# A change to a kernel

A Trainium2 kernel in Tile. Each change is traced through the code before it is run; then its result is given, and at the end why.

## The inputs

From the reference program:

~~~python
D_MODEL = 1024
BATCH = 1
SEQ = 512
DEPTH = 2
EPS = 1e-6
DA_HEADS = 8
DA_QK_DIM = 64
DA_V_DIM = 2 * DA_QK_DIM
DA_WIDTH = DA_HEADS * DA_V_DIM
Q_BLOCK = 128
ML_HEADS = 4
ML_QK_DIM = 128
ML_V_DIM = 256
ML_WIDTH = ML_HEADS * ML_V_DIM
ML_CHUNK = 128
CONV_WIDTH = 4
SG_GROUPS = 8
SG_CHUNK = 128
SG_WIDTH = 2 * D_MODEL
SG_GROUP_DIM = SG_WIDTH // SG_GROUPS
EVEN_SIZES = (
    DA_HEADS * 2 * DA_QK_DIM,
    DA_HEADS * 2 * DA_QK_DIM,
    DA_WIDTH,
    DA_WIDTH,
    2 * ML_HEADS * ML_QK_DIM,
    ML_WIDTH,
    ML_HEADS,
    ML_HEADS,
    ML_WIDTH,
    ML_WIDTH,
)
EVEN_IN = sum(EVEN_SIZES)
ODD_SIZES = (SG_WIDTH, SG_WIDTH, SG_WIDTH)
ODD_IN = sum(ODD_SIZES)
DEPTH_2 = 1
N_META = 16
CONV_WIDTH_2 = 3
D_CONV = D_MODEL
CONV_GROUPS = 16
SB_HEAD_DIM = 64
SB_HEADS = 16
D_ATTN = SB_HEADS * SB_HEAD_DIM
N_BRANCH = 2
D_IN = 3 * D_CONV + 3 * D_ATTN + N_BRANCH * D_MODEL
D_FF = 2816
RMS_EPS = 1e-6
_drawn_inputs = setup_inputs
def setup_inputs(seed=0):
    out = dict(first_inputs(seed))
    for name, value in second_inputs(seed + 1).items():
        if name != "x":
            out[name + "_2"] = value
    return out
def setup_inputs(seed=0):
    import zlib
    import numpy as np
    out = dict(_drawn_inputs(seed))
    spreads = {}
    factors = {'l0_b_igate': 64.0,
     'l0_conv_b': 3.16,
     'l0_lambda_q2': 5.565,
     'l0_lambda_k2': 27.493,
     'b_gate_2': 8.0,
     'l0_lambda_q1': 64.0,
     'l0_lambda_k1': 64.0}
    for name, (base, spread) in spreads.items():
        noise = np.random.default_rng([zlib.crc32(name.encode()), seed]).standard_normal(out[name].shape)
        drawn = base * np.exp(spread * noise) if base else spread * noise
        out[name] = __import__('jax').numpy.asarray(drawn.astype(out[name].dtype))
    for name, factor in factors.items():
        out[name] = (out[name] * factor).astype(out[name].dtype)
    return out
~~~

## The kernel

This version passes the check below. Parts that the changes do not touch are left out, as marked.

~~~python
from contextlib import ExitStack
import concourse.bass as bass
import concourse.tile as tile
from concourse import mybir
from concourse._compat import with_exitstack
F32 = mybir.dt.float32
F32R = mybir.dt.float32r
BF16 = mybir.dt.bfloat16
AF = mybir.ActivationFunctionType
ALU = mybir.AluOpType
AX = mybir.AxisListType
PSUM = bass.MemoryType.PSUM
EPS = 1e-6
MARK = lambda n: None
NEG = -1.0e30
SET_LN_EXP = 6
SET_GELU = 11
SET_SIGMOID = 2
NBANK = {"mm": 3, "at": 5}
D = 1024
S = 512
KT = 8
META = 16
L2 = 528
Q0 = 12
NQ = 516
HQ = 258
FF = 2816
@with_exitstack
def kernel_body(ctx: ExitStack, tc: tile.TileContext, a, out):
    nc = tc.nc
    V, A, G, T = nc.vector, nc.scalar, nc.gpsimd, nc.tensor
    pp = ctx.enter_context(tc.tile_pool(name="pp", bufs=1, space=PSUM))
    dr = ctx.enter_context(tc.tile_pool(name="dr", bufs=1, space=bass.MemoryType.DRAM))
    const = ctx.enter_context(tc.tile_pool(name="const", bufs=1))
    xsp = ctx.enter_context(tc.tile_pool(name="xsp", bufs=18))
    wrp = ctx.enter_context(tc.tile_pool(name="wrp", bufs=3))
    wsp = ctx.enter_context(tc.tile_pool(name="wsp", bufs=3))
    nrm = ctx.enter_context(tc.tile_pool(name="nrm", bufs=1))
    def load_set(set_id):
        ins = mybir.InstLoadActFuncSet(
            name=nc.get_next_instruction_name(), act_func_set_id=set_id,
            engine=mybir.EngineType.Activation, ins=[], outs=[])
        tc.keep_in_program_order(A.add_instruction(ins))
    def pst(tag, n=512, name="ps"):
        return pp.tile([128, n], F32, tag=tag, name=name, bufs=NBANK[tag])
    def split(src, hi, lo):
        A.copy(hi, src)
        V.tensor_tensor(lo, src, hi.bitcast(F32), op=ALU.subtract)
    def split_scaled(src, sc, hi, lo):
        A.activation(hi, src, AF.Copy, scale=sc)
        V.scalar_tensor_tensor(lo, src, sc, hi.bitcast(F32), op0=ALU.mult, op1=ALU.subtract)
    def load_w(w, k0, nk, c0, ncol):
        raw = wrp.tile([128, nk, ncol], F32, tag="wraw", name="wraw")
        nc.sync.dma_start(raw, w[k0 * 128:(k0 + nk) * 128, c0:c0 + ncol].rearrange("(k p) c -> p k c", p=128))
        return raw
    def split_w(raw, pool=None, tag=""):
        pool = pool or wsp
        sh = list(raw.shape)
        hi = pool.tile(sh, F32R, tag="whi" + tag, name="whi")
        lo = pool.tile(sh, F32R, tag="wlo" + tag, name="wlo")
        split(raw, hi, lo)
        return hi, lo
    def mm3(ps, ah, al, bh, bl, first, last, **kw):
        T.matmul(ps, lhsT=ah, rhs=bh, start=first, stop=False, **kw)
        T.matmul(ps, lhsT=ah, rhs=bl, start=False, stop=False, **kw)
        T.matmul(ps, lhsT=al, rhs=bh, start=False, stop=last, **kw)
    def w_cols(w, c0, n):
        for c in range(c0, c0 + n, 128):
            yield split_w(load_w(w, 0, KT, c, 128))
    def proj(wt, xs, c0, n):
        ps = pst("mm", n)
        wh, wl = wt
        for k in range(KT):
            mm3(ps, wh[:, k, :], wl[:, k, :], xs[k][0][:, c0:c0 + n], xs[k][1][:, c0:c0 + n], k == 0, k == KT - 1)
        return ps
    def ctile(shape, dt=F32, name="c"):
        return const.tile(shape, dt, tag=name, name=name)
    MARK('init')
    load_set(SET_LN_EXP)
    ones = ctile([128, 128], name="ones")
    G.memset(ones, 1.0)
    ident = ctile([128, 128], name="ident")
    G.affine_select(ident, ones, pattern=[[1, 128]], compare_op=ALU.is_equal, fill=0.0, base=0, channel_multiplier=-1)
    identb = ctile([128, 128], BF16, name="identb")
    A.copy(identb, ident)
    epsc = ctile([128, 1], name="epsc")
    G.memset(epsc, EPS)
    onesr = ctile([128, 128], F32R, name="onesr")
    A.copy(onesr, ones)
    def mask(name, n, base, cm, step, op, fill):
        m = ctile([128, n], BF16, name=name)
        with tc.tile_pool(name="scr_" + name, bufs=1) as scr:
            f = scr.tile([128, n], F32, name="f")
            G.memset(f, 0.0)
            G.affine_select(f, f, pattern=[[step, n]], compare_op=op, fill=fill, base=base, channel_multiplier=cm)
            A.copy(m, f)
        return m
    m_qs = mask("m_qs", 128, 0, 1, -1, ALU.is_ge, NEG)
    m_sq = mask("m_sq", 128, 0, 1, -1, ALU.is_gt, NEG)
    m_mt = mask("m_mt", META, Q0, 1, -1, ALU.is_gt, NEG)
# ... lines 102 to 109 left out
    def pv(name, i):
        c = col0[name] + i
        return pcol[:, c:c + 1]
    hd = dr.tile([KT, 128, L2], F32, name="hd")
    h = [None] * KT
    def new_h(pool):
        for i in range(KT):
            h[i] = pool.tile([128, L2], F32, tag=f"h{i}", name=f"h{i}")
    def load_h(pool, c0, n):
        new_h(pool)
        for i in range(KT):
            G.dma_start(h[i][:, c0:c0 + n], hd[i][:, c0:c0 + n])
    def save_h(i, c0, n):
        G.dma_start(hd[i][:, c0:c0 + n], h[i][:, c0:c0 + n])
    def new_xs():
        return (xsp.tile([128, L2], F32R, tag="xs", name="xh"), xsp.tile([128, L2], F32R, tag="xs", name="xl"))
    def make_xs(i, gname, c0, n, st):
        xh, xl = new_xs()
        hs = h[i][:, c0:c0 + n]
        split_scaled(hs, pv(gname, i), xh[:, :n], xl[:, :n])
        if i == 0:
            st["acc"] = nrm.tile([128, L2], F32, tag="acc", name="acc")
            G.tensor_tensor(st["acc"][:, :n], hs, hs, op=ALU.mult)
        else:
            sq = nrm.tile([128, L2], F32, tag="sq", name="sq", bufs=2)
            A.activation(sq[:, :n], hs, AF.Square)
            G.tensor_tensor(st["acc"][:, :n], st["acc"][:, :n], sq[:, :n], op=ALU.add)
        return xh, xl
    def rsqrt_rows(ps, dst, width):
        A.activation(dst, ps, AF.Ln, scale=1.0 / width, bias=epsc[:, 0:1])
        A.activation(dst, dst, AF.Exp, scale=-0.5)
    def stats_bc(acc, n, width):
        r = nrm.tile([128, L2], F32, tag="rbc", name="rbc")
        step = n if n <= 512 else n // 2
        for o in range(0, n, step):
            ps = pst("at", step, "ps_st")
            T.matmul(ps, lhsT=ones, rhs=acc[:, o:o + step], start=True, stop=True)
            rsqrt_rows(ps, r[:, o:o + step], width)
        return r
    def stats_tok(acc, width):
        ps = pst("at", 4, "ps_rt")
        for t in range(4):
            T.matmul(ps[:, t:t + 1], lhsT=acc[:, t * 128:(t + 1) * 128], rhs=ones[:, 0:1], start=True, stop=True)
        r = nrm.tile([128, 4], F32, tag="rtok", name="rtok")
        rsqrt_rows(ps, r, width)
        return r
    def sigmoid_exp(d, pool, tag, bufs, n):
        s = pool.tile([128, n], F32, tag=tag, name="sg", bufs=bufs)
        V.tensor_scalar(s, d, -80.0, None, op0=ALU.max)
        A.activation(s, s, AF.Exp, scale=-1.0)
        A.activation(s, s, AF.Ln, bias=1.0)
        A.activation(s, s, AF.Exp, scale=-1.0)
        return s
    def post_norm(yo, acc, c0, n, gname, nxt):
        r = stats_bc(acc, n, D)
        for i in range(KT):
            V.scalar_tensor_tensor(yo[i][:, :n], yo[i][:, :n], pv(gname, i), r[:, :n], op0=ALU.mult, op1=ALU.mult)
            V.tensor_tensor(h[i][:, c0:c0 + n], h[i][:, c0:c0 + n], yo[i][:, :n], op=ALU.add)
            nxt(i)
    def evac_y(ps_list, i, st, yt=None):
        if yt is None:
            yt = xsp.tile([128, L2], F32, tag="xs", name="yo")
        o = 0
        if i == 0:
            st["acc"] = nrm.tile([128, L2], F32, tag="acc", name="acc2")
        for ps in ps_list:
            m = ps.shape[-1]
            A.copy(yt[:, o:o + m], ps)
            if i == 0:
                A.activation(st["acc"][:, o:o + m], ps, AF.Square)
            else:
                sq = nrm.tile([128, L2], F32, tag="sq", name="sq", bufs=2)
                A.activation(sq[:, :m], ps, AF.Square)
                V.tensor_tensor(st["acc"][:, o:o + m], st["acc"][:, o:o + m], sq[:, :m], op=ALU.add)
            o += m
        return yt
    def out_proj(w, nk, y, st):
        yo = []
        for tags in (("at",) * 4, ("mm", "mm", "mm", "at")):
# ... lines 189 to 202 left out
    st = {}
    with tc.tile_pool(name="start", bufs=1) as sp:
        xt = []
        for t in range(4):
            x_t = sp.tile([128, D], F32, tag=f"xt{t}", name=f"xt{t}")
            nc.sync.dma_start(x_t, a["x"][0, t * 128:(t + 1) * 128, :])
            xt.append(x_t)
        prow = [sp.tile([128, 128], F32, tag=f"prow{i}", name=f"prow{i}") for i in range(2)]
# ... lines 211 to 233 left out
        xs = []
# ... lines 235 to 241 left out
        mt = sp.tile([META, D], F32, tag="meta", name="mt")
        A.dma_start(mt, a["meta_tokens_2"])
        psm = pp.tile([128, KT, META], F32, tag="at", name="ps_m", bufs=5)
# ... lines 245 to 249 left out
        lam4 = sp.tile([1, 4, 64], F32, tag="lam4", name="lam4")
        for i, nm in enumerate(("l0_lambda_q1", "l0_lambda_q2", "l0_lambda_k1", "l0_lambda_k2")):
            A.dma_start(lam4[:, i, :], a[nm].rearrange("(o c) -> o c", o=1))
        lam2 = sp.tile([1, 2, 64], F32, tag="lam2", name="lam2")
        V.tensor_tensor(lam2, lam4[:, 0:2, :], lam4[:, 2:4, :], op=ALU.mult)
        lamr = sp.tile([1, 4], F32, tag="lamr", name="lamr")
# ... lines 256 to 259 left out
        ps = pst("at", 4, "ps_lam")
# ... lines 261 to 271 left out
        rt = stats_tok(st["acc"], D)
    def tok_proj(w, c0, xs):
        halves = [split_w(load_w(w, k, 4, c0, 256)) for k in (0, 4)]
        for t in range(4):
            ps = pst("mm", 256, "ps_v")
            for k in range(KT):
                wh, wl = halves[k // 4]
                c = slice(t * 128, (t + 1) * 128)
                mm3(ps, xs[k][0][:, c], xs[k][1][:, c], wh[:, k % 4, :], wl[:, k % 4, :], k == 0, k == KT - 1)
            yield t, ps
    w = a["l0_w_in"]
    with ExitStack() as l0:
        yp = l0.enter_context(tc.tile_pool(name="y0", bufs=1))
        y = [yp.tile([128, S], F32, tag=f"y{i}", name=f"y{i}") for i in range(16)]
        with tc.tile_pool(name="l0", bufs=1) as lp:
            def lt(tag, bufs=1, n=S, dt=F32, p=128, name=None):
                return lp.tile([p, n] if isinstance(n, int) else [p] + list(n), dt, tag=tag, name=name or tag, bufs=bufs)
            def v_proj(c0):
                vh = lt("vh", 2, (4, 256), F32R)
                vl = lt("vl", 2, (4, 256), F32R)
                for t, ps in tok_proj(w, c0, xs):
                    split_scaled(ps, rt[:, t:t + 1], vh[:, t, :], vl[:, t, :])
                return vh, vl
            def silu_gate(ps):
                z = lt("t", 2)
                V.tensor_tensor(z, ps, rb, op=ALU.mult)
                sg = sigmoid_exp(z, lp, "sg", 3, S)
                G.tensor_tensor(sg, sg, z, op=ALU.mult)
                return sg
# ... lines 301 to 352 left out
            V.tensor_copy(acol, ps)
            def row_bc(src, hd_, masked=False):
                ps = pst("at", S, "ps_bc")
                T.matmul(ps, lhsT=sel[:, hd_, :], rhs=src, start=True, stop=not masked)
                if masked:
                    T.matmul(ps, lhsT=identb, rhs=m_st.rearrange("p a b -> p (a b)"), start=False, stop=True)
                return ps
            def qk_proj(c0, ti, nm):
                ps = proj(next(w_cols(w, c0, 128)), xs, 0, S)
                t_ = lt("t", 2)
# ... lines 363 to 519 left out
        with tc.tile_pool(name="h1", bufs=1) as hp:
# ... lines 521 to 525 left out
            def nxt(i):
                xs.append(make_xs(i, "l1_pre_g", META, S, st2))
                save_h(i, META, S)
# ... lines 529 to 532 left out
    rt = stats_tok(st2["acc"], D)
    load_set(SET_GELU)
    with ExitStack() as l1:
        yp = l1.enter_context(tc.tile_pool(name="y1", bufs=1))
        y = [yp.tile([128, S], F32, tag=f"y{i}", name=f"y{i}") for i in range(16)]
        with tc.tile_pool(name="l1", bufs=1) as lp:
            def lt(tag, bufs=1, n=S, dt=F32, p=128, name=None):
                return lp.tile([p, n] if isinstance(n, int) else [p] + list(n), dt, tag=tag, name=name or tag, bufs=bufs)
# ... lines 541 to 562 left out
            for g in range(8):
# ... lines 564 to 591 left out
                for m in range(2):
# ... lines 593 to 595 left out
                    A.activation(th, z, AF.Tanh, scale=0.5)
                    V.scalar_tensor_tensor(th, th, 1.0, z, op0=ALU.add, op1=ALU.mult)
                    V.scalar_tensor_tensor(y[2 * g + m], th, 0.5, vs[m], op0=ALU.mult, op1=ALU.mult)
        MARK('L1out')
        with tc.tile_pool(name="h2", bufs=1) as hp:
            load_h(hp, 0, L2)
            st = {}
            yo = out_proj(a["l1_w_out"], 16, y, st)
            load_set(SET_LN_EXP)
            st2 = {}
            xs = []
            def nxt(i):
                xs.append(make_xs(i, "g_pre_mix_2", 0, L2, st2))
                save_h(i, 0, L2)
            post_norm(yo, st["acc"], META, S, "l1_post_g", nxt)
    w = a["w_in_2"][0]
    with ExitStack() as b2:
        my = b2.enter_context(tc.tile_pool(name="my", bufs=1))
        rb = stats_bc(st2["acc"], L2, D)
        load_set(SET_SIGMOID)
        def proj2(wt, xs, c0, hn):
            return [proj(wt, xs, c0, hn), proj(wt, xs, c0 + hn, hn)]
        def evac_r(pss, c0, hn, dst):
            for i, ps in enumerate(pss):
                V.tensor_tensor(dst[:, i * hn:(i + 1) * hn], ps, rb[:, c0 + i * hn:c0 + (i + 1) * hn], op=ALU.mult)
        def yot():
            return [my.tile([128, NQ], F32R, tag="yo", name="yo", bufs=16) for _ in range(2)]
        part = [my.tile([128, NQ], F32, tag=f"part{i}", name=f"part{i}") for i in range(KT)]
        mx = tc.alloc_tile_pool(name="mx", bufs=1)
        def mt_(tag, bufs=1, n=NQ, dt=F32, p=128):
            return mx.tile([p, n] if isinstance(n, int) else [p] + list(n), dt, tag=tag, name=tag, bufs=bufs)
        MARK('MXconv')
        yc = []
        bw, cw, hw = (w_cols(w, o, D) for o in (0, 1024, 2048))
        for m in range(KT):
            cc = mt_("t1", 2, L2)[:, :NQ]
            evac_r(proj2(next(cw), xs, Q0, HQ), Q0, HQ, cc)
            hc = mt_("t2", 2)
            evac_r(proj2(next(hw), xs, Q0, HQ), Q0, HQ, hc)
            G.tensor_tensor(cc, cc, hc, op=ALU.mult)
            V.tensor_scalar(hc, cc, pv("conv_w_mix_2", 16 + m), None, op0=ALU.mult)
            for tp in (1, 2):
                V.scalar_tensor_tensor(hc[:, tp:], cc[:, :NQ - tp], pv("conv_w_mix_2", (2 - tp) * 8 + m), hc[:, tp:],
                                       op0=ALU.mult, op1=ALU.add)
            bt = mt_("t3", 1, L2)[:, :NQ]
            evac_r(proj2(next(bw), xs, Q0, HQ), Q0, HQ, bt)
            V.tensor_tensor(bt, bt, hc, op=ALU.mult)
            yh, yl = yot()
            split(bt, yh, yl)
            yc.append((yh, yl))
        def gated(gate_c0, bi, wp, src, emit):
            gw = w_cols(w, gate_c0, D)
            pw = w_cols(wp, 0, D)
            for m in range(KT):
                gt = mt_("t1", 2, L2)[:, :NQ]
                evac_r(proj2(next(gw), xs, Q0, HQ), Q0, HQ, gt)
                A.activation(gt, gt, AF.Sigmoid, bias=pv("b_gate_2", bi * 8 + m))
                emit(m, proj2(next(pw), src, 0, HQ), gt)
        def emit_conv(m, pss, sg):
            for i, ps in enumerate(pss):
                V.tensor_tensor(part[m][:, i * HQ:(i + 1) * HQ], ps, sg[:, i * HQ:(i + 1) * HQ], op=ALU.mult)
        MARK('MXpc')
        gated(6144, 0, a["w_proj_conv_2"][0], yc, emit_conv)
        MARK('MXatt')
        vbuf = []
        for i in range(2):
            t4 = [mt_(f"v{i}{p}", 1, (4, 256), F32R) for p in "hl"]
            t1 = [mt_(f"vm{i}{p}", 1, 256, F32R, META) for p in "hl"]
            for x_ in t4 + t1:
                G.memset(x_.bitcast(F32), 0.0)
            vbuf.append((t4, t1))
        ot = []
        kw, vw, qw = (w_cols(w, o, D) for o in (4096, 5120, 3072))
        for m in range(KT):
            kt = mt_("t1", 2, L2)
            evac_r(proj2(next(kw), xs, 0, 264), 0, 264, kt)
            kh, kl = mt_("kh", 2, L2, F32R), mt_("kl", 2, L2, F32R)
            split(kt, kh, kl)
            qt = mt_("t2", 2)
            evac_r(proj2(next(qw), xs, Q0, HQ), Q0, HQ, qt)
            qh, ql = mt_("qh", 2, NQ, F32R), mt_("ql", 2, NQ, F32R)
            split_scaled(qt, 0.125, qh, ql)
            vt = mt_("t3", 1, L2)
            evac_r(proj2(next(vw), xs, 0, 264), 0, 264, vt)
            (vh, vl), (vmh, vml) = vbuf[m % 2]
            ps = pst("at", S, "ps_vt").rearrange("p (a b) -> p a b", a=4)
            for b in range(4):
                T.transpose(ps[:, b, :], vt[:, META + b * 128:META + (b + 1) * 128], ident)
            pm = pst("at", 128, "ps_vm")
            T.transpose(pm[:META, :], vt[:, :META], ident)
            for hh in range(2):
                sc = slice(hh * 64, hh * 64 + 64)
                dc = slice(hh * 192, hh * 192 + 64)
                split(ps[:, :, sc], vh[:, :, dc], vl[:, :, dc])
                split(pm[:META, sc], vmh[:, dc], vml[:, dc])
            po = pst("at", S, "ps_o")
            first = True
            amts = []
            for hh in range(2):
                pr = slice(64 * hh, 64 * hh + 64)
                vc = slice(hh * 128, hh * 128 + 128)
                pa = pst("at", S, "ps_am")
                for qb in range(4):
                    n = 128 * (qb + 1)
                    nk = META + n
                    qs = slice(4 + 128 * qb, 4 + n)
                    ps = pst("at", S, "ps_z")
                    fc = mt_("fc", 3, 530)
                    bt = mt_("bt", 3, L2)
                    if nk <= S:
                        parts = [(ps, 0, nk)]
                    else:
                        parts = [(pst("at", META, "ps_zm"), 0, META), (ps, META, n)]
                    for p_, k0, kn in parts:
                        has_diag = k0 + kn == nk
                        mm3(p_[:, :kn], qh[pr, qs], ql[pr, qs], kh[pr, k0:k0 + kn], kl[pr, k0:k0 + kn], True, not has_diag)
                        if has_diag:
                            T.matmul(p_[:, kn - 128:kn], lhsT=identb, rhs=m_sq, start=False, stop=True)
                        A.activation(fc[:, k0:k0 + kn], p_[:, :kn], AF.Sigmoid, scale=-1.0)
                        A.activation(bt[:, k0:k0 + kn], p_[:, :kn], AF.Sigmoid)
                    G.memset(fc[:, nk:nk + 1], 1.0)
                    V.tensor_tensor_scan(out=fc[:, nk - 1::-1], data0=fc[:, nk - 1::-1], data1=fc[:, nk - 1::-1],
                                         initial=1.0, op0=ALU.mult, op1=ALU.bypass)
                    V.tensor_tensor(bt[:, :nk], bt[:, :nk], fc[:, 1:nk + 1], op=ALU.mult)
                    pt = pst("at", S, "ps_aT")
                    for s in range(qb + 1):
                        T.transpose(pt[:, s * 128:(s + 1) * 128], bt[:, META + s * 128:META + (s + 1) * 128], ident)
                    T.transpose(pa[:META, qb * 128:n], bt[:, :META], ident)
                    ah, al = mt_("ah", 2, S, F32R), mt_("al", 2, S, F32R)
                    split(pt[:, :n], ah[:, :n], al[:, :n])
                    for s in range(qb + 1):
                        ss = slice(s * 128, (s + 1) * 128)
                        mm3(po[:, qb * 128:n], vh[:, s, vc], vl[:, s, vc], ah[:, ss], al[:, ss], first, False,
                            skip_group_check=True)
                        first = False
                amh, aml = mt_("amh", 1, S, F32R, META), mt_("aml", 1, S, F32R, META)
                split(pa[:META, :], amh, aml)
                mm3(po, vmh[:, vc], vml[:, vc], amh, aml, False, hh == 1, skip_group_check=True)
            fm, bm = mt_("fm", 1, (2, META + 1)), mt_("bm", 1, (2, META))
            G.memset(fm[:, :, META:META + 1], 1.0)
            for hh in range(2):
                pr = slice(64 * hh, 64 * hh + 64)
                zm = pst("at", META, "ps_zq")
                mm3(zm, qh[pr, 0:128], ql[pr, 0:128], kh[pr, :META], kl[pr, :META], True, False)
                T.matmul(zm, lhsT=identb, rhs=m_mt, start=False, stop=True)
                A.activation(fm[:, hh, :META], zm, AF.Sigmoid, scale=-1.0)
                A.activation(bm[:, hh, :], zm, AF.Sigmoid)
            for hh in range(2):
                V.tensor_tensor_scan(out=fm[:, hh, META - 1::-1], data0=fm[:, hh, META - 1::-1],
                                     data1=fm[:, hh, META - 1::-1], initial=1.0, op0=ALU.mult, op1=ALU.bypass)
            V.tensor_tensor(bm, bm, fm[:, :, 1:], op=ALU.mult)
            pa = pst("at", 8, "ps_aq")
            for hh in range(2):
                T.transpose(pa[:META, hh * 4:hh * 4 + 4], bm[0:4, hh, :], ident[0:4, 0:4])
            aqh, aql = mt_("aqh", 1, 8, F32R, META), mt_("aql", 1, 8, F32R, META)
            split(pa[:META, :], aqh, aql)
            pq = pst("at", 4, "ps_oq")
            for hh in range(2):
                vc = slice(hh * 128, hh * 128 + 128)
                mm3(pq, vmh[:, vc], vml[:, vc], aqh[:, hh * 4:hh * 4 + 4], aql[:, hh * 4:hh * 4 + 4], hh == 0, hh == 1)
            oh, ol = yot()
            split(pq, oh[:, :4], ol[:, :4])
            split(po, oh[:, 4:], ol[:, 4:])
            ot.append((oh, ol))
        def emit_attn(m, pss, sg):
            for i, ps in enumerate(pss):
                s_ = slice(i * HQ, (i + 1) * HQ)
                V.tensor_tensor(sg[:, s_], ps, sg[:, s_], op=ALU.mult)
            G.tensor_tensor(part[m], part[m], sg, op=ALU.add)
        MARK('MXpa')
        gated(7168, 1, a["w_proj_attn_2"][0], ot, emit_attn)
        MARK('MXout')
        mg = []
        for m in range(KT):
            xh, xl = new_xs()
            split(part[m], xh[:, :NQ], xl[:, :NQ])
            mg.append((xh, xl))
        st = {}
        yo = []
        load_set(SET_LN_EXP)
        mx.release()
        mx_h = b2.enter_context(tc.tile_pool(name="h3", bufs=1))
        load_h(mx_h, Q0, NQ)
        ow = w_cols(a["w_out_2"][0], 0, D)
        for m in range(KT):
            yo.append(evac_y(proj2(next(ow), mg, 0, HQ), m, st, part[m]))
        st2 = {}
        xs = []
        def nxt(i):
            xs.append(make_xs(i, "g_pre_ffn_2", Q0, NQ, st2))
            save_h(i, Q0, NQ)
        post_norm(yo, st["acc"], Q0, NQ, "g_post_mix_2", nxt)
        rb = stats_bc(st2["acc"], NQ, D)
    MARK('FFup')
    load_set(SET_GELU)
    with ExitStack() as ff:
        fp = ff.enter_context(tc.tile_pool(name="fp", bufs=2))
        act = [fp.tile([128, S], F32, tag=f"act{i}", name=f"act{i}", bufs=1) for i in range(22)]
        gpb = fp.tile([128, D], F32, tag="gpb", name="gpb", bufs=1)
        wu = a["w_up_gate_2"][0]
        uw, gw = w_cols(wu, 0, FF), w_cols(wu, FF, FF)
        for m in range(22):
            wt = next(uw)
            u = fp.tile([128, NQ], F32, tag="u", name="u")
            for i in range(2):
                ps = proj(wt, xs, i * HQ, HQ)
                V.tensor_tensor(u[:, i * HQ:(i + 1) * HQ], ps, rb[:, i * HQ:(i + 1) * HQ], op=ALU.mult)
            cv = fp.tile([128, S], F32, tag="cv", name="cv")
# ... lines 804 to 811 left out
        ht = [fp.tile([128, D], F32, tag=f"ht{t}", name=f"ht{t}", bufs=1) for t in range(4)]
        for i in range(KT):
            hl = fp.tile([128, S], F32, tag="hl", name="hl")
# ... lines 815 to 820 left out
        for i in range(2):
            grow = nrm.tile([128, L2], F32, tag="sq", name="grow", bufs=2)
# ... lines 823 to 830 left out
        pss = [[pst(next(tags), S, "ps_d") for _ in range(2)] for _ in range(4)]
        def down(k, t, ah, al, wh, wl):
            for i in range(2):
                cs = slice(i * 512, (i + 1) * 512)
                mm3(pss[t][i], ah[:, t * 128:(t + 1) * 128], al[:, t * 128:(t + 1) * 128], wh[:, cs], wl[:, cs],
                    k == 0, k == 21)
        held = []
# ... lines 838 to 847 left out
        for t in range(4):
            for k, *ops in held:
                down(k, t, *ops)
            sq = nrm.tile([128, L2], F32, tag="sq", name="sq", bufs=2)[:, :S]
            ss = fp.tile([128, 3], F32, tag="ss", name="ss")
# ... lines 853 to 856 left out
            for i in range(2):
                cs = slice(i * 512, (i + 1) * 512)
                o_ = fp.tile([128, S], F32, tag="u", name="o_")
# ... lines 860 to 862 left out
_INS = [
# ... lines 864 to 869 left out
def kernel(**inputs):
# ... lines 871 to 875 left out
    for name in _INS:
        arr = _np.ascontiguousarray(inputs[name])
        arrays[f"in_{name}_dram"] = arr
        aps[name] = nc.dram_tensor(f"in_{name}_dram", arr.shape, mybir.dt.from_np(arr.dtype), kind="ExternalInput").ap()
    out = nc.dram_tensor("out_0_dram", (1, S, D), F32, kind="ExternalOutput").ap()
# ... lines 881 to 885 left out
~~~

## The check

Each version is built for the chip and then run in the instruction-level simulator with its race detector on. The run must end, and the outputs must be finite and agree with the reference within bounds. A version can fail by a data race, a semaphore race, a deadlock, NaN or inf, wrong values, a read of memory that it has not written, or a refusal by the build. The simulator fills memory that was never written with NaN and refuses most reads of bytes that still belong to an earlier tile. Tile gives a tile its slot at its first write; tiles of one tag take their slots in the order in which the code first writes them, while other ready work may be reordered; a deadlock over slots is found when the kernel is built. The race detector takes semaphore waits and drains, with what follows from them, as order. Queue order serves between TensorE's matmuls and transposes, except in the row-tile case below; on another engine it does not order a compute instruction's write after an earlier compute instruction's read, whatever the distance. It also counts as data races, when nothing orders them, two engines on one PSUM bank and 32-partition quadrant, reads included; two matmuls from different row tiles of one tiling mode into one bank and quadrant; and two Pool instructions in which different Q7 cores both read or both write the same 16 partitions, the cores being counted from each operand's start partition. A wait on an engine's compute instruction covers its earlier compute instructions. Most reads of SBUF or PSUM bytes last written under another tensor's name are refused, padding included.

## Change 1, to the kernel above

~~~diff
--- before.py
+++ after.py
@@ -97,8 +97,6 @@
             A.copy(m, f)
         return m
     m_qs = mask("m_qs", 128, 0, 1, -1, ALU.is_ge, NEG)
-    m_sq = mask("m_sq", 128, 0, 1, -1, ALU.is_gt, NEG)
-    m_mt = mask("m_mt", META, Q0, 1, -1, ALU.is_gt, NEG)
     vecs = [
         ("l0_pre_g", 8), ("l0_conv_w", 32), ("l0_conv_b", 8), ("l0_da_head_g", 1), ("l0_ml_head_g", 2),
         ("l0_post_g", 8), ("l1_pre_g", 8), ("l1_sg_norm_g", 16), ("l1_post_g", 8), ("g_pre_mix_2", 8),
@@ -136,7 +134,7 @@
             G.tensor_tensor(st["acc"][:, :n], st["acc"][:, :n], sq[:, :n], op=ALU.add)
         return xh, xl
     def rsqrt_rows(ps, dst, width):
-        A.activation(dst, ps, AF.Ln, scale=1.0 / width, bias=epsc[:, 0:1])
+        A.activation(dst, ps, AF.Ln, scale=1.0 / width, bias=epsc[:ps.shape[0], 0:1])
         A.activation(dst, dst, AF.Exp, scale=-0.5)
     def stats_bc(acc, n, width):
         r = nrm.tile([128, L2], F32, tag="rbc", name="rbc")
@@ -612,158 +610,264 @@
     with ExitStack() as b2:
         my = b2.enter_context(tc.tile_pool(name="my", bufs=1))
         rb = stats_bc(st2["acc"], L2, D)
-        load_set(SET_SIGMOID)
         def proj2(wt, xs, c0, hn):
             return [proj(wt, xs, c0, hn), proj(wt, xs, c0 + hn, hn)]
         def evac_r(pss, c0, hn, dst):
             for i, ps in enumerate(pss):
                 V.tensor_tensor(dst[:, i * hn:(i + 1) * hn], ps, rb[:, c0 + i * hn:c0 + (i + 1) * hn], op=ALU.mult)
-        def yot():
-            return [my.tile([128, NQ], F32R, tag="yo", name="yo", bufs=16) for _ in range(2)]
-        part = [my.tile([128, NQ], F32, tag=f"part{i}", name=f"part{i}") for i in range(KT)]
+        def tt(tag, bufs):
+            return my.tile([128, L2], F32, tag=tag, name=tag, bufs=bufs)
+        MARK('MXatt')
+        of = [my.tile([128, NQ], F32, tag=f"of{i}", name=f"of{i}") for i in range(KT)]
+        mx = tc.alloc_tile_pool(name="mxa", bufs=1)
+        def mt_(tag, bufs=1, n=S, dt=F32, p=128):
+            return mx.tile([p, n] if isinstance(n, int) else [p] + list(n), dt, tag=tag, name=tag, bufs=bufs)
+        MR = 48
+        xsm = [mt_("xm" + p, 1, (KT, MR), F32R) for p in "hl"]
+        accm = mt_("accm", 1, MR)
+        for x_ in xsm:
+            G.memset(x_.bitcast(F32), 0.0)
+        G.memset(accm, 1.0)
+        for r in (0, 32):
+            G.tensor_copy(accm[:, r:r + META], st2["acc"][:, :META])
+            for i in range(KT):
+                for x_, y_ in zip(xsm, xs[i]):
+                    G.tensor_copy(x_[:, i, r:r + META], y_[:, :META].bitcast(F32))
+        rt = stats_tok(st2["acc"][:, META:], D)
+        ps = pst("at", 1, "ps_rm")
+        T.matmul(ps[:MR, :], lhsT=accm, rhs=ones[:, 0:1], start=True, stop=True)
+        rtm = mt_("rtm", 1, 1)
+        rsqrt_rows(ps[:MR, :], rtm[:MR, :], D)
+        tri = mt_("tri", 1, 128, F32R)
+        triq = mt_("triq", 1, MR, F32R, MR)
+        nones = mt_("nones", 1, 128, F32R)
+        sums = [mt_(f"sums{hh}", 1, MR, F32R) for hh in range(2)]
+        m_st = mt_("m_st", 1, 128, BF16)
+        m_qm = mt_("m_qm", 1, (KT, 4), BF16, MR)
+        f = mt_("e", 4)
+        G.memset(f[:, :256], -1.0)
+        A.copy(nones, f[:, :128])
+        G.affine_select(f[:, 128:256], f[:, :128], pattern=[[-1, 128]], compare_op=ALU.is_ge, fill=0.0, base=0,
+                        channel_multiplier=1)
+        A.copy(tri, f[:, 128:256])
+        G.memset(triq.bitcast(F32), 0.0)
+        for r in (0, 32):
+            A.copy(triq[r:r + META, r:r + META], f[0:META, 128:128 + META])
+        for hh, x_ in enumerate(sums):
+            G.memset(x_.bitcast(F32), 0.0)
+            A.copy(x_[:, 32 * hh:32 * hh + META], f[:, :META])
+        G.memset(f[:, 256:512], 0.0)
+        G.affine_select(f[:, 256:384], f[:, 256:384], pattern=[[1, 128]], compare_op=ALU.is_gt, fill=NEG, base=0,
+                        channel_multiplier=-1)
+        A.copy(m_st, f[:, 256:384])
+        fq = f[:, 384:416].rearrange("p (a b) -> p a b", a=KT)
+        G.affine_select(fq, fq, pattern=[[0, KT], [1, 4]], compare_op=ALU.is_gt, fill=NEG, base=Q0,
+                        channel_multiplier=-1)
+        A.copy(m_qm[:32], fq[:32])
+        A.copy(m_qm[32:], fq[:META])
+        vbuf = [[mt_(f"v{i}{p}", 1, (4, 256), F32R) for p in "hl"] for i in range(3)]
+        vm = [mt_(f"vm{p}", 1, 1024, F32R, MR) for p in "hl"]
+        km = [mt_(f"km{p}", 1, (KT, MR), F32R) for p in "hl"]
+        q4 = [mt_(f"q4{p}", 1, (KT, 4), F32R) for p in "hl"]
+        k2 = [[mt_(f"k2{i}{p}", 1, 128, F32R) for p in "hl"] for i in range(2)]
+        for x_ in [x_ for v_ in vbuf + k2 for x_ in v_] + vm + km:
+            G.memset(x_.bitcast(F32), 0.0)
+        def values(g):
+            ws = [split_w(load_w(w, k, 4, 5120 + 256 * g, 256)) for k in (0, 4)]
+            for t in range(5):
+                ps = pst("mm", 256, "ps_v")
+                mr = 128 if t < 4 else MR
+                for k in range(KT):
+                    wh, wl = ws[k // 4]
+                    if t < 4:
+                        c = slice(META + t * 128, META + (t + 1) * 128)
+                        xh, xl = (x_[:, c] for x_ in xs[k])
+                    else:
+                        xh, xl = (x_[:, k, :] for x_ in xsm)
+                    mm3(ps[:mr], xh, xl, wh[:, k % 4, :], wl[:, k % 4, :], k == 0, k == KT - 1)
+                if t < 4:
+                    for j in range(2):
+                        vh, vl = (x_[:, t, :].rearrange("p (b d) -> p b d", b=2)[:, :, :64]
+                                  for x_ in vbuf[(2 * g + j) % 3])
+                        split_scaled(ps[:, 128 * j:128 * j + 128].rearrange("p (b d) -> p b d", b=2),
+                                     rt[:, t:t + 1], vh, vl)
+                else:
+                    for hh in range(2):
+                        r = slice(32 * hh, 32 * hh + META)
+                        vh, vl = (x_[r, 256 * g:256 * (g + 1)].rearrange("p (a b d) -> p a b d", a=2, b=2)[:, :, hh, :]
+                                  for x_ in vm)
+                        split_scaled(ps[r, :].rearrange("p (a b d) -> p a b d", a=2, b=2)[:, :, hh, :],
+                                     rtm[r, :], vh, vl)
+        kw = dict(skip_group_check=True)
+        def soft(ps, p=128, n=S):
+            V.tensor_scalar(ps, ps, 80.0, None, op0=ALU.min)
+            e = mt_("e", 4)[:p, :n]
+            A.activation(e, ps, AF.Exp)
+            A.activation(e, e, AF.Ln, bias=1.0)
+            eh, el = mt_("eh", 4, S, F32R)[:p, :n], mt_("el", 4, S, F32R)[:p, :n]
+            V.tensor_copy(eh, e)
+            V.tensor_tensor(el, e, eh.bitcast(F32), op=ALU.subtract)
+            return e, eh, el
+        def weights(ps, p=128, n=S):
+            a_ = mt_("aw", 1)[:p, :n]
+            A.activation(a_, ps, AF.Exp)
+            ah, al = mt_("ah", 2, S, F32R)[:p, :n], mt_("al", 2, S, F32R)[:p, :n]
+            split(a_, ah, al)
+            return ah, al
+        def minus(ps, m_, sp, c0, n):
+            for x_ in sp:
+                T.matmul(ps, lhsT=m_, rhs=x_[:, c0:c0 + n], start=False, stop=False, **kw)
+        kw_, qw_ = (w_cols(w, o, D) for o in (4096, 3072))
+        for m in range(KT):
+            kt = tt("t1", 2)
+            evac_r(proj2(next(kw_), xs, 0, 264), 0, 264, kt)
+            kh, kl = mt_("kh", 2, L2, F32R), mt_("kl", 2, L2, F32R)
+            split(kt, kh, kl)
+            qt = tt("t2", 1)[:, :NQ]
+            evac_r(proj2(next(qw_), xs, Q0, HQ), Q0, HQ, qt)
+            qh, ql = mt_("qh", 2, NQ, F32R), mt_("ql", 2, NQ, F32R)
+            split_scaled(qt, 0.125, qh, ql)
+            if m % 2 == 0:
+                values(m // 2)
+            vh, vl = vbuf[m % 3]
+            for x_, y_ in zip(km, (kh, kl)):
+                for hh in range(2):
+                    r = slice(64 * hh, 64 * hh + 64)
+                    G.tensor_copy(x_[r, m, 32 * hh:32 * hh + META], y_[r, :META].bitcast(F32))
+            for x_, y_ in zip(k2[m % 2], (kh, kl)):
+                G.tensor_copy(x_[64:], y_[64:, META + 256:META + 384].bitcast(F32))
+            for x_, y_ in zip(q4, (qh, ql)):
+                G.tensor_copy(x_[:, m, :], y_[:, :4].bitcast(F32))
+            def scores(ps, hh, b, start):
+                pr = slice(64 * hh, 64 * hh + 64)
+                ks = slice(META + 128 * b, META + 128 * b + 128)
+                qs = slice(4 + 128 * b, NQ)
+                if hh == 1 and b == 2:
+                    mm3(ps, *k2[m % 2], qh[:, qs], ql[:, qs], start, False, **kw)
+                else:
+                    mm3(ps, kh[pr, ks], kl[pr, ks], qh[pr, qs], ql[pr, qs], start, False, **kw)
+                T.matmul(ps[:, :128], lhsT=identb, rhs=m_st, start=False, stop=True, **kw)
+            ms = slice(128 * m, 128 * m + 128)
+            pm = pst("at", S, "ps_zm")
+            mm3(pm[:MR], km[0][:, m, :], km[1][:, m, :], qh[:, 4:], ql[:, 4:], True, True, **kw)
+            pc = pst("at", S, "ps_z2")
+            scores(pc[:, :256], 0, 2, True)
+            scores(pc[:, 256:], 1, 2, False)
+            sc = soft(pc)
+            _, emh, eml = soft(pm[:MR], MR)
+            minus(pm[:MR], triq, (emh, eml), 0, S)
+            po_first = [True]
+            po = None
+            def pv_(n0, a_, c0, hh, b):
+                vs = slice(64 * hh, 64 * hh + 128)
+                for l_, r_ in ((vh, 0), (vh, 1), (vl, 0)):
+                    T.matmul(po[:, n0:], lhsT=l_[:, b, vs], rhs=a_[r_][:, c0:c0 + S - n0], start=po_first[0],
+                             stop=False, **kw)
+                    po_first[0] = False
+            for hh in range(2):
+                ps = pst("at", S, "ps_z13")
+                scores(ps[:, 384:], hh, 3, True)
+                scores(ps[:, :384], hh, 1, False)
+                e, eh, el = soft(ps)
+                ps0 = pst("at", S, "ps_z0")
+                scores(ps0, hh, 0, True)
+                e0, e0h, e0l = soft(ps0)
+                minus(ps[:, 384:], tri, (eh, el), 384, 128)
+                minus(ps[:, :384], tri, (eh, el), 0, 384)
+                minus(ps[:, 128:384], nones, sc[1:], 256 * hh, 256)
+                minus(ps[:, 256:384], nones, (eh, el), 384, 128)
+                minus(pc[:, 256 * hh:256 * hh + 256], tri, sc[1:], 256 * hh, 256)
+                minus(pc[:, 256 * hh + 128:256 * hh + 256], nones, (eh, el), 384, 128)
+                G.tensor_tensor(e[:, 128:384], e[:, 128:384], sc[0][:, 256 * hh:256 * hh + 256], op=ALU.add)
+                G.tensor_tensor(e[:, 256:384], e[:, 256:384], e[:, 384:], op=ALU.add)
+                gh, gl = mt_("gh", 1, S, F32R), mt_("gl", 1, S, F32R)
+                V.tensor_copy(gh[:, :384], e[:, :384])
+                V.tensor_tensor(gl[:, :384], e[:, :384], gh[:, :384].bitcast(F32), op=ALU.subtract)
+                minus(ps0, tri, (e0h, e0l), 0, S)
+                minus(ps0[:, 128:], nones, (gh, gl), 0, 384)
+                G.tensor_tensor(e0[:, 128:], e0[:, 128:], e[:, :384], op=ALU.add)
+                gh, gl = mt_("gh", 1, S, F32R), mt_("gl", 1, S, F32R)
+                V.tensor_copy(gh, e0)
+                V.tensor_tensor(gl, e0, gh.bitcast(F32), op=ALU.subtract)
+                minus(pm[:MR], sums[hh], (gh, gl), 0, S)
+                ab = weights(ps)
+                if po is None:
+                    po = pst("at", S, "ps_o")
+                pv_(384, ab, 384, hh, 3)
+                pv_(128, ab, 0, hh, 1)
+                aa = weights(ps0)
+                pv_(0, aa, 0, hh, 0)
+            ac = weights(pc)
+            for hh in range(2):
+                pv_(256, ac, 256 * hh, hh, 2)
+            am = weights(pm[:MR], MR)
+            mm3(po, vm[0][:, ms], vm[1][:, ms], *am, False, True, **kw)
+            A.copy(of[m][:, 4:], po)
+        pm = pst("at", 32, "ps_zq")
+        for m in range(KT):
+            c = slice(4 * m, 4 * m + 4)
+            mm3(pm[:MR, c], km[0][:, m, :], km[1][:, m, :], q4[0][:, m, :], q4[1][:, m, :], m == 0, False, **kw)
+        T.matmul(pm[:MR], lhsT=identb[:MR, :MR], rhs=m_qm.rearrange("p a b -> p (a b)"), start=False, stop=True, **kw)
+        _, emh, eml = soft(pm[:MR], MR, 32)
+        minus(pm[:MR], triq, (emh, eml), 0, 32)
+        ah, al = weights(pm[:MR], MR, 32)
+        po = pst("at", 32, "ps_oq")
+        for m in range(KT):
+            c = slice(4 * m, 4 * m + 4)
+            ms = slice(128 * m, 128 * m + 128)
+            mm3(po[:, c], vm[0][:, ms], vm[1][:, ms], ah[:, c], al[:, c], True, True)
+        for m in range(KT):
+            A.copy(of[m][:, :4], po[:, 4 * m:4 * m + 4])
+        mx.release()
         mx = tc.alloc_tile_pool(name="mx", bufs=1)
-        def mt_(tag, bufs=1, n=NQ, dt=F32, p=128):
-            return mx.tile([p, n] if isinstance(n, int) else [p] + list(n), dt, tag=tag, name=tag, bufs=bufs)
+        def yot(tag):
+            return [mx.tile([128, NQ], F32R, tag=tag, name=tag, bufs=16) for _ in range(2)]
+        part = [mx.tile([128, NQ], F32, tag=f"part{i}", name=f"part{i}") for i in range(KT)]
         MARK('MXconv')
         yc = []
         bw, cw, hw = (w_cols(w, o, D) for o in (0, 1024, 2048))
         for m in range(KT):
-            cc = mt_("t1", 2, L2)[:, :NQ]
+            cc = tt("t1", 2)[:, :NQ]
             evac_r(proj2(next(cw), xs, Q0, HQ), Q0, HQ, cc)
-            hc = mt_("t2", 2)
+            hc = tt("t2", 1)[:, :NQ]
             evac_r(proj2(next(hw), xs, Q0, HQ), Q0, HQ, hc)
             G.tensor_tensor(cc, cc, hc, op=ALU.mult)
             V.tensor_scalar(hc, cc, pv("conv_w_mix_2", 16 + m), None, op0=ALU.mult)
             for tp in (1, 2):
                 V.scalar_tensor_tensor(hc[:, tp:], cc[:, :NQ - tp], pv("conv_w_mix_2", (2 - tp) * 8 + m), hc[:, tp:],
                                        op0=ALU.mult, op1=ALU.add)
-            bt = mt_("t3", 1, L2)[:, :NQ]
+            bt = tt("t3", 1)[:, :NQ]
             evac_r(proj2(next(bw), xs, Q0, HQ), Q0, HQ, bt)
             V.tensor_tensor(bt, bt, hc, op=ALU.mult)
-            yh, yl = yot()
+            yh, yl = yot("yc")
             split(bt, yh, yl)
             yc.append((yh, yl))
+        ot = []
+        for m in range(KT):
+            oh, ol = yot("yo")
+            split(of[m], oh, ol)
+            ot.append((oh, ol))
         def gated(gate_c0, bi, wp, src, emit):
             gw = w_cols(w, gate_c0, D)
             pw = w_cols(wp, 0, D)
             for m in range(KT):
-                gt = mt_("t1", 2, L2)[:, :NQ]
+                gt = tt("t1", 2)[:, :NQ]
                 evac_r(proj2(next(gw), xs, Q0, HQ), Q0, HQ, gt)
                 A.activation(gt, gt, AF.Sigmoid, bias=pv("b_gate_2", bi * 8 + m))
                 emit(m, proj2(next(pw), src, 0, HQ), gt)
-        def emit_conv(m, pss, sg):
+        def emit_attn(m, pss, sg):
             for i, ps in enumerate(pss):
                 V.tensor_tensor(part[m][:, i * HQ:(i + 1) * HQ], ps, sg[:, i * HQ:(i + 1) * HQ], op=ALU.mult)
-        MARK('MXpc')
-        gated(6144, 0, a["w_proj_conv_2"][0], yc, emit_conv)
-        MARK('MXatt')
-        vbuf = []
-        for i in range(2):
-            t4 = [mt_(f"v{i}{p}", 1, (4, 256), F32R) for p in "hl"]
-            t1 = [mt_(f"vm{i}{p}", 1, 256, F32R, META) for p in "hl"]
-            for x_ in t4 + t1:
-                G.memset(x_.bitcast(F32), 0.0)
-            vbuf.append((t4, t1))
-        ot = []
-        kw, vw, qw = (w_cols(w, o, D) for o in (4096, 5120, 3072))
-        for m in range(KT):
-            kt = mt_("t1", 2, L2)
-            evac_r(proj2(next(kw), xs, 0, 264), 0, 264, kt)
-            kh, kl = mt_("kh", 2, L2, F32R), mt_("kl", 2, L2, F32R)
-            split(kt, kh, kl)
-            qt = mt_("t2", 2)
-            evac_r(proj2(next(qw), xs, Q0, HQ), Q0, HQ, qt)
-            qh, ql = mt_("qh", 2, NQ, F32R), mt_("ql", 2, NQ, F32R)
-            split_scaled(qt, 0.125, qh, ql)
-            vt = mt_("t3", 1, L2)
-            evac_r(proj2(next(vw), xs, 0, 264), 0, 264, vt)
-            (vh, vl), (vmh, vml) = vbuf[m % 2]
-            ps = pst("at", S, "ps_vt").rearrange("p (a b) -> p a b", a=4)
-            for b in range(4):
-                T.transpose(ps[:, b, :], vt[:, META + b * 128:META + (b + 1) * 128], ident)
-            pm = pst("at", 128, "ps_vm")
-            T.transpose(pm[:META, :], vt[:, :META], ident)
-            for hh in range(2):
-                sc = slice(hh * 64, hh * 64 + 64)
-                dc = slice(hh * 192, hh * 192 + 64)
-                split(ps[:, :, sc], vh[:, :, dc], vl[:, :, dc])
-                split(pm[:META, sc], vmh[:, dc], vml[:, dc])
-            po = pst("at", S, "ps_o")
-            first = True
-            amts = []
-            for hh in range(2):
-                pr = slice(64 * hh, 64 * hh + 64)
-                vc = slice(hh * 128, hh * 128 + 128)
-                pa = pst("at", S, "ps_am")
-                for qb in range(4):
-                    n = 128 * (qb + 1)
-                    nk = META + n
-                    qs = slice(4 + 128 * qb, 4 + n)
-                    ps = pst("at", S, "ps_z")
-                    fc = mt_("fc", 3, 530)
-                    bt = mt_("bt", 3, L2)
-                    if nk <= S:
-                        parts = [(ps, 0, nk)]
-                    else:
-                        parts = [(pst("at", META, "ps_zm"), 0, META), (ps, META, n)]
-                    for p_, k0, kn in parts:
-                        has_diag = k0 + kn == nk
-                        mm3(p_[:, :kn], qh[pr, qs], ql[pr, qs], kh[pr, k0:k0 + kn], kl[pr, k0:k0 + kn], True, not has_diag)
-                        if has_diag:
-                            T.matmul(p_[:, kn - 128:kn], lhsT=identb, rhs=m_sq, start=False, stop=True)
-                        A.activation(fc[:, k0:k0 + kn], p_[:, :kn], AF.Sigmoid, scale=-1.0)
-                        A.activation(bt[:, k0:k0 + kn], p_[:, :kn], AF.Sigmoid)
-                    G.memset(fc[:, nk:nk + 1], 1.0)
-                    V.tensor_tensor_scan(out=fc[:, nk - 1::-1], data0=fc[:, nk - 1::-1], data1=fc[:, nk - 1::-1],
-                                         initial=1.0, op0=ALU.mult, op1=ALU.bypass)
-                    V.tensor_tensor(bt[:, :nk], bt[:, :nk], fc[:, 1:nk + 1], op=ALU.mult)
-                    pt = pst("at", S, "ps_aT")
-                    for s in range(qb + 1):
-                        T.transpose(pt[:, s * 128:(s + 1) * 128], bt[:, META + s * 128:META + (s + 1) * 128], ident)
-                    T.transpose(pa[:META, qb * 128:n], bt[:, :META], ident)
-                    ah, al = mt_("ah", 2, S, F32R), mt_("al", 2, S, F32R)
-                    split(pt[:, :n], ah[:, :n], al[:, :n])
-                    for s in range(qb + 1):
-                        ss = slice(s * 128, (s + 1) * 128)
-                        mm3(po[:, qb * 128:n], vh[:, s, vc], vl[:, s, vc], ah[:, ss], al[:, ss], first, False,
-                            skip_group_check=True)
-                        first = False
-                amh, aml = mt_("amh", 1, S, F32R, META), mt_("aml", 1, S, F32R, META)
-                split(pa[:META, :], amh, aml)
-                mm3(po, vmh[:, vc], vml[:, vc], amh, aml, False, hh == 1, skip_group_check=True)
-            fm, bm = mt_("fm", 1, (2, META + 1)), mt_("bm", 1, (2, META))
-            G.memset(fm[:, :, META:META + 1], 1.0)
-            for hh in range(2):
-                pr = slice(64 * hh, 64 * hh + 64)
-                zm = pst("at", META, "ps_zq")
-                mm3(zm, qh[pr, 0:128], ql[pr, 0:128], kh[pr, :META], kl[pr, :META], True, False)
-                T.matmul(zm, lhsT=identb, rhs=m_mt, start=False, stop=True)
-                A.activation(fm[:, hh, :META], zm, AF.Sigmoid, scale=-1.0)
-                A.activation(bm[:, hh, :], zm, AF.Sigmoid)
-            for hh in range(2):
-                V.tensor_tensor_scan(out=fm[:, hh, META - 1::-1], data0=fm[:, hh, META - 1::-1],
-                                     data1=fm[:, hh, META - 1::-1], initial=1.0, op0=ALU.mult, op1=ALU.bypass)
-            V.tensor_tensor(bm, bm, fm[:, :, 1:], op=ALU.mult)
-            pa = pst("at", 8, "ps_aq")
-            for hh in range(2):
-                T.transpose(pa[:META, hh * 4:hh * 4 + 4], bm[0:4, hh, :], ident[0:4, 0:4])
-            aqh, aql = mt_("aqh", 1, 8, F32R, META), mt_("aql", 1, 8, F32R, META)
-            split(pa[:META, :], aqh, aql)
-            pq = pst("at", 4, "ps_oq")
-            for hh in range(2):
-                vc = slice(hh * 128, hh * 128 + 128)
-                mm3(pq, vmh[:, vc], vml[:, vc], aqh[:, hh * 4:hh * 4 + 4], aql[:, hh * 4:hh * 4 + 4], hh == 0, hh == 1)
-            oh, ol = yot()
-            split(pq, oh[:, :4], ol[:, :4])
-            split(po, oh[:, 4:], ol[:, 4:])
-            ot.append((oh, ol))
-        def emit_attn(m, pss, sg):
+        def emit_conv(m, pss, sg):
             for i, ps in enumerate(pss):
                 s_ = slice(i * HQ, (i + 1) * HQ)
                 V.tensor_tensor(sg[:, s_], ps, sg[:, s_], op=ALU.mult)
             G.tensor_tensor(part[m], part[m], sg, op=ALU.add)
+        load_set(SET_SIGMOID)
         MARK('MXpa')
         gated(7168, 1, a["w_proj_attn_2"][0], ot, emit_attn)
+        MARK('MXpc')
+        gated(6144, 0, a["w_proj_conv_2"][0], yc, emit_conv)
         MARK('MXout')
         mg = []
         for m in range(KT):
@@ -778,7 +882,7 @@
         load_h(mx_h, Q0, NQ)
         ow = w_cols(a["w_out_2"][0], 0, D)
         for m in range(KT):
-            yo.append(evac_y(proj2(next(ow), mg, 0, HQ), m, st, part[m]))
+            yo.append(evac_y(proj2(next(ow), mg, 0, HQ), m, st, of[m]))
         st2 = {}
         xs = []
         def nxt(i):
~~~

### Trace

1. The diff, hunk by hunk.
 - Masks: `m_sq` and `m_mt` leave `const`.
 - `rsqrt_rows`: the bias becomes `epsc[:ps.shape[0], 0:1]`.
 - Mixer start: `load_set(SET_SIGMOID)` moves down to just before `gated`. `of`, `t1`, `t2` and `t3` go into `my`, and a pool `mxa` holds the attention tiles.
 - Attention: rewritten in log space with keys on partitions. PSUM tag `at` carries `pm`, `pc`, `ps`, `ps0` and `po`; tag `mm` carries projections and `values`.
 - Second pool `mx`: `part`, `yc` and `yo`. The order of the two `gated` calls swaps.
 - Output: `evac_y` writes `of[m]` instead of `part[m]`.

2. Is the activation table right? `SET_LN_EXP` was loaded before `post_norm` of layer 1. The new attention uses Exp, Ln and Copy only. Sigmoid appears only in `gated`, after `load_set(SET_SIGMOID)`, and the load is kept in program order. Ln and Exp return after the later `load_set(SET_LN_EXP)`.

3. Space during attention, in bytes per partition.
 - `mxa` small tiles: xm 3072, accm 192, tri 512, triq 192, nones 512, sums 384, m_st 256, m_qm 64, about 5184.
 - `mxa` rest: e 8192, vbuf 24576, vm 8192, km 3072, q4 256, k2 2048, eh/el 16384, aw 2048, ah/al 8192, gh/gl 4096, kh/kl 8448, qh/ql 8256. `mxa` is about 98,950.
 - `my`: 16,512 + 8,448 = 24,960.
 - The earlier version held 49,536 in `my` and about 72,960 in `mx`, so growth is about 1.4 KB, less 288 from the masks.
 - xsp 38,016, wrp 12,288, wsp 24,576 and nrm about 8,460 bring the visible sum to about 207,250. Printed constants add about 2 KB, against about 208 KiB. The lines that make `pcol` are left out, but it is a column table of one float per entry. The sum fits by a few KB; the exact margin cannot be formed.
 - The second phase, 82,560 + 24,960, is smaller.

4. Can slots of `at` (5) lock? First writes run `pm`, `pc`, `ps`, `ps0`, `po`, then `ps` and `ps0` for hh=1. Five have been first written at `po`. The sixth waits for `weights(ps)` of hh=0, whose Exp needs only `minus` terms already issued; the seventh waits for `weights(ps0)` likewise. At the next m, `pm` and `pc` reuse released slots. Tag `e` has 4 slots: `sc` stays through hh=1, the `pm` tile frees after its el, and e/e0 of hh=0 free after the `gl` and `pm` inputs. `gh` with one slot waits for `minus(ps0[:, 128:])`, which precedes it. No cycle.

5. Accumulation bits. In `ps`, block 3 starts with `start=True` on columns 384:512, clearing the bank. Block 1 then uses `start=False` on clear bits and overwrites. `pc` does the same with halves 0:256 and 256:512. `soft` writes min(z, 80) back into PSUM from VectorE; the Trainium skill's PSUM page says such writes leave the bits alone, so the later `minus` adds to the capped value. In `po` only the first `pv_` (columns 384:) starts; columns 128:384 and 0:128 are then overwritten on clear bits and added on set ones.

6. Row tiles in one bank. Would `pc` mix rows 0:64 and 64:128? For hh=1, b=2 the code takes `k2`, whose lower half is zero, with `qh[:, qs]` over 128 rows, so no second 64-row tile enters. `pm` uses `km` over 128 rows and `triq` over 48 rows from 0. `ps` and `ps0` each stay with one hh. Within one tile, no pair of different row tiles of one mode shares a bank.

7. Arithmetic. `tri` keeps -1 where s' >= s, so `z - sum softplus` is log beta times the later (1-beta).
 - Block 1 columns 128:384 are queries 256..511 and lose block 2; columns 256:384 lose block 3 through `(eh, el)` at 384.
 - `pc` columns 128:256 of each half lose block 3.
 - `e` gathers blocks 1 to 3 and `ps0[:, 128:]` loses it; `e0` plus that sum goes to `pm` through `sums[hh]`, only in columns 32hh..32hh+15.
 - Masked z is -1e30: softplus 0, weight 0. Exp of 80 is finite.

8. Padding rows 16:32 of `pm`. `km` is zeroed, so z=0 and softplus is ln 2, but `triq` is zero there and `vm` rows are zero, so weight 1 contributes nothing. `xsm` is zeroed and `accm` holds 1.0, so `rtm` is finite. `m_qm[:32]` and `m_qm[32:]` cover all 48 rows.

9. Value layout. The view `(b d)`, b=2, `[:64]`, fills 0:64 and 128:192. hh=0 reads 0:128 (v0, zeros); hh=1 reads 64:192 (zeros, v1). `vbuf[m % 3]`: g=0 writes 0,1; g=1 writes 2,0; g=3 writes 0,1. m reads the matching one. `vm` rows 0:16 hold hh=0 columns, 32:48 hh=1.

10. Pool cores. Does a shifted Pool operand meet a full one? `G.tensor_copy(x_[r, m, 32 * hh:...])` with r=64:128 writes `km`, which `G.memset` wrote from partition 0. Cores counted from the start are 0..3 against 4..7 on partitions 64..127. The same holds for `k2`. The copies wait on `kh`/`kl` from ScalarE and VectorE, which do not depend on the `km` memset, the last one issued. So only a Pool-on-Pool wait orders the pair.

11. Does that wait exist? The two touch the same bytes of one tile, so it is a write-after-write dependency, which Tile records and for which it generates the semaphores. The Trainium skill's GPSIMD page demands a wait where a later Pool instruction reads what another core wrote; whether the generator emits one here is not shown in the kernel. Next, `k2` copies (start 64) precede `q4` copies (start 0) with different tiles: the cores differ on 64..127, but the bytes are disjoint, so "same memory" does not hold. Reads of `kh` rows 64: always start at 64, so the cores agree. The place stays open, and it is the main risk.

12. Later phase. `mx.release()` precedes the new pool; `of` lives in `my` and is fully written (columns 4: per m, then :4). `split(of[m], oh, ol)` reads it before `evac_y` overwrites it. `part` is written by `emit_attn` before `emit_conv` adds. The last 4-query product restarts with `start=True` per m, each finishing its own three matmuls first.

13. Weighing. Values, slots, banks and space close. The riskiest new access is the `km`/`k2` copy at partition 64 over a full-tile memset, closed by Tile's write-after-write tracking on the same tile. A second, smaller risk is the tight space. The forecast is a pass, with a data race as the likeliest alternative.

Verdict before the run: it passes the check (chance of passing: 60 in 100).

### Result

The version passed the check.

## Why change 1 passed

A near version deadlocked:

~~~text
DeadlockException: Deadlock detected!
Tile ps_zm_9922 (needed by I-9923, InstMatmult from kernel.py::65) is waiting for a slot of tag 'at' of pool 'pp' (bufs=5); all of that tag's slots are held by ps_z0_9912, ps_z0_9917, ps_z13_9861, ps_z13_9883, ps_z2_9870.
Tile qh_10545 (needed by I-10547, InstActivation from kernel.py::51) is waiting for a slot of tag 'qh' (without tag= or offset=, a tile's tag is its name) of pool 'mxa' (bufs=2); all of that tag's slots are held by qh_10197, qh_9692.
[cut]
~~~

From that version to this one (the hunks that bear on the fault; 4 others are left out):

~~~diff
--- before.py
+++ after.py
@@ -710,5 +710,5 @@
             return e, eh, el
         def weights(ps, p=128, n=S):
-            a_ = mt_("e", 4)[:p, :n]
+            a_ = mt_("aw", 1)[:p, :n]
             A.activation(a_, ps, AF.Exp)
             ah, al = mt_("ah", 2, S, F32R)[:p, :n], mt_("al", 2, S, F32R)[:p, :n]
@@ -748,36 +748,29 @@
                     mm3(ps, kh[pr, ks], kl[pr, ks], qh[pr, qs], ql[pr, qs], start, False, **kw)
                 T.matmul(ps[:, :128], lhsT=identb, rhs=m_st, start=False, stop=True, **kw)
-            pb, pa = [], []
+            ms = slice(128 * m, 128 * m + 128)
+            pm = pst("at", S, "ps_zm")
+            mm3(pm[:MR], km[0][:, m, :], km[1][:, m, :], qh[:, 4:], ql[:, 4:], True, True, **kw)
+            pc = pst("at", S, "ps_z2")
+            scores(pc[:, :256], 0, 2, True)
+            scores(pc[:, 256:], 1, 2, False)
+            sc = soft(pc)
+            _, emh, eml = soft(pm[:MR], MR)
+            minus(pm[:MR], triq, (emh, eml), 0, S)
+            po_first = [True]
+            po = None
+            def pv_(n0, a_, c0, hh, b):
+                vs = slice(64 * hh, 64 * hh + 128)
+                for l_, r_ in ((vh, 0), (vh, 1), (vl, 0)):
+                    T.matmul(po[:, n0:], lhsT=l_[:, b, vs], rhs=a_[r_][:, c0:c0 + S - n0], start=po_first[0],
+                             stop=False, **kw)
+                    po_first[0] = False
             for hh in range(2):
                 ps = pst("at", S, "ps_z13")
                 scores(ps[:, 384:], hh, 3, True)
                 scores(ps[:, :384], hh, 1, False)
-                pb.append(ps)
-                if hh == 0:
-                    pc = pst("at", S, "ps_z2")
-                    scores(pc[:, :256], 0, 2, True)
-                    sb = [soft(ps)]
-            scores(pc[:, 256:], 1, 2, False)
-            sc = soft(pc)
-            sb.append(soft(pb[1]))
-            for hh in range(2):
-                ps = pst("at", S, "ps_z0")
-                scores(ps, hh, 0, True)
-                pa.append(ps)
-            pm = pst("at", S, "ps_zm")
-            mm3(pm[:MR], km[0][:, m, :], km[1][:, m, :], qh[:, 4:], ql[:, 4:], True, True, **kw)
-            _, emh, eml = soft(pm[:MR], MR)
-            minus(pm[:MR], triq, (emh, eml), 0, S)
-            po = None
-            def pv_(n0, a_, c0, hh, b):
-                vs = slice(64 * hh, 64 * hh + 128)
-                for l_, r_, first in ((vh, 0, po_first[0]), (vh, 1, False), (vl, 0, False)):
-                    T.matmul(po[:, n0:], lhsT=l_[:, b, vs], rhs=a_[r_][:, c0:c0 + S - n0], start=first, stop=False, **kw)
-                po_first[0] = False
-            po_first = [True]
-            g0 = []
-            for hh in range(2):
-                e, eh, el = sb[hh]
-                ps = pb[hh]
+                e, eh, el = soft(ps)
+                ps0 = pst("at", S, "ps_z0")
+                scores(ps0, hh, 0, True)
+                e0, e0h, e0l = soft(ps0)
                 minus(ps[:, 384:], tri, (eh, el), 384, 128)
                 minus(ps[:, :384], tri, (eh, el), 0, 384)
@@ -791,7 +784,6 @@
                 V.tensor_copy(gh[:, :384], e[:, :384])
                 V.tensor_tensor(gl[:, :384], e[:, :384], gh[:, :384].bitcast(F32), op=ALU.subtract)
-                e0, e0h, e0l = soft(pa[hh])
-                minus(pa[hh], tri, (e0h, e0l), 0, S)
-                minus(pa[hh][:, 128:], nones, (gh, gl), 0, 384)
+                minus(ps0, tri, (e0h, e0l), 0, S)
+                minus(ps0[:, 128:], nones, (gh, gl), 0, 384)
                 G.tensor_tensor(e0[:, 128:], e0[:, 128:], e[:, :384], op=ALU.add)
                 gh, gl = mt_("gh", 1, S, F32R), mt_("gl", 1, S, F32R)
~~~

The easiest place to break is slots of tag `at` in pool `pp` (bufs=5). By the settled Tile rule, tiles of one tag take slots in the code's first-write order.

The near version first writes two `ps_z13`, one `ps_z2` and two `ps_z0` before `ps_zm`. Its message names exactly those five as holders, with `ps_zm_9922` waiting.

The likely rest of the cycle: `ps_z13` is freed by `weights`, whose scratch was `mt_("e", 4)`. Under tag `e`, two `soft(ps)` results, `sc` and the `pm` result come first, and the `pm` result needs `ps_zm`. So `weights` stands behind the tile that waits for the slot `weights` would free. The wait on `qh_10545` looks like a consequence.

The passing version writes `pm = pst("at", S, "ps_zm")` first, then `pc`, `ps`, `ps0` and `po`: exactly five. `weights(ps)` and `weights(ps0)` of head 0 then free the two slots that head 1 asks for. `soft(ps0)` now stands beside its scores, and `weights` has its own tag, `a_ = mt_("aw", 1)[:p, :n]`. Whether that tag or the reordering alone would suffice was not run.

On a chip. No chip run of this version is shown, and a pass in the simulator leaves that open.

The trace in hindsight. The forecast was right. Step 4 decided it: five `at` tiles are first written up to `po`, and the sixth and seventh wait only for weights that can run.

One detail there is loosely put: "e/e0 of hh=0 free after the `gl` and `pm` inputs". `minus(pm[:MR], sums[hh], (gh, gl), 0, S)` reads `gh` and `gl`; the last reader of `e` is the Pool add into `e0`, and of `e0` the subtraction into `gl`.

Steps 3, 5 to 9 and 12 recount correctly, 207,252 bytes visible included. Step 3's margin rested on left-out constants; the build settles that it fits. Step 11 left the Pool write-after-write wait open and step 13 made it the main risk; the pass shows the detector accepted that order, and the near message points to slots instead. Step 11 also cleared the `k2` and `q4` copies because their bytes are disjoint; the check counts different Q7 cores on the same 16 partitions, so disjoint bytes do not clear that pair, and what orders it is not shown.

To carry over. When a change moves PSUM tile creation or shares a scratch tag between steps, list each tag's first writes in code order against its bufs, and check, for each tile that has to wait, that the releaser of at least one held slot needs neither that tile nor one queued later, under any tag.
